# A change to a kernel

A Trainium2 kernel in raw Bass. Each change is traced through the code before it is run; then its result is given, and at the end why.

## The inputs

From the reference program:

~~~python
D_MODEL = 1024
BATCH = 1
SEQ = 256
DEPTH = 2
CHUNK = 64
Q_BLOCK = 128
P_DIM = 256
MLA_HEADS = 8
MLA_NOPE = 64
MLA_ROPE = 32
MLA_V = 64
Q_LORA = 256
KV_LORA = 256
ROPE_BASE = 10000.0
SB_HEADS = 8
SB_DIM = 64
FOX_HEADS = 16
FOX_DIM = 64
D_FF = ((-(-8 * D_MODEL // 3)) + 255) // 256 * 256
DEEPNORM_ALPHA = (2.0 * DEPTH) ** 0.25
DEEPNORM_BETA = (8.0 * DEPTH) ** -0.25
N_EVEN = (DEPTH + 1) // 2
N_ODD = DEPTH // 2
IN_A = Q_LORA + KV_LORA + MLA_ROPE
IN_B = 3 * SB_HEADS * SB_DIM
IN_C = 3 * FOX_HEADS * FOX_DIM + FOX_HEADS
MIX_A = MLA_HEADS * MLA_V + SB_HEADS * SB_DIM
MIX_C = FOX_HEADS * FOX_DIM
DEPTH_2 = 1
D_MIX = D_MODEL
RET_HEADS = 4
RET_DK = 128
RET_DV = 128
RET_CHUNK = 128
NSA_HEADS = 8
NSA_KV_GROUPS = 2
NSA_HPG = NSA_HEADS // NSA_KV_GROUPS
NSA_DH = 64
CMP_LEN = 32
CMP_STRIDE = 16
CMP_HID = 256
SEL_BLOCK = 64
SEL_TOPN = 16
WINDOW = 512
FORCED_SCORE = 1e9
ROPE_THETA = 10000.0
PEER_HEADS = 8
PEER_NKEYS = 128
PEER_TOPK = 16
PEER_DQ = 256
def setup_inputs(seed=0):
    out = dict(first_inputs(seed))
    for name, value in second_inputs(seed + 1).items():
        if name != "x":
            out[name + "_2"] = value
    return out
def setup_inputs(seed=0):
    import zlib
    import numpy as np
    out = dict(_drawn_inputs(seed))
    spreads = {}
    factors = {'a_q_norm': 8.0,
     'a_kv_norm': 8.0,
     'ple_b_gate': 8.0,
     'b_ada_2': 3.448,
     'g_norm_mix_2': 8.0,
     'pe_cmp_k_2': 8.0,
     'pe_cmp_v_2': 8.0,
     'w_cmp_k1_2': 3.569,
     'b_cmp_k1_2': 8.0,
     'w_cmp_k2_2': 3.546,
     'b_cmp_v1_2': 40.966,
     'g_norm_ffn_2': 7.647,
     'g_norm_final_2': 7.789}
    for name, (base, spread) in spreads.items():
        noise = np.random.default_rng([zlib.crc32(name.encode()), seed]).standard_normal(out[name].shape)
        drawn = base * np.exp(spread * noise) if base else spread * noise
        out[name] = __import__('jax').numpy.asarray(drawn.astype(out[name].dtype))
    for name, factor in factors.items():
        out[name] = (out[name] * factor).astype(out[name].dtype)
    return out
~~~

## The kernel

This version passes the check below. Parts that the changes do not touch are left out, as marked.

~~~python
from contextlib import ExitStack
import numpy as np
import concourse.bass as bass
from concourse import mybir
F32 = mybir.dt.float32
F32R = mybir.dt.float32r
U32 = mybir.dt.uint32
ALU = mybir.AluOpType
ACT = mybir.ActivationFunctionType
AX = mybir.AxisListType
ENG = mybir.EngineType
P = 128
S = 256
NT = S // P
D = 1024
KD = D // P
HALF = 512
# ... lines 18 to 21 left out
DH = 64
# ... lines 23 to 28 left out
CMPH = 256
NE = 128
PH = 8
TOPK = 16
FIRST = 36
TB = 4
ROUTES = S // TB
LEAD = FIRST + ROUTES
RING = 3
AHEAD = 3
BODY = 2 * RING
PIECE = 1024
BIG = 1.0e30
TINY = float(np.finfo(np.float32).tiny)
KEEP = {}
EARLY = {}
# ... lines 45 to 64 left out
    def did(self, instruction):
        instruction.then_inc(self.sem, 1)
        self.n += 1
        return (self.sem, self.n)
    def wait(self, *results):
        for r in results:
            if r is None:
                continue
            sem, value = r
            if self.seen.get(id(sem), 0) < value:
                self.e.wait_ge(sem, value)
                self.seen[id(sem)] = value
def build(nc, a, out):
# ... lines 78 to 80 left out
    T, C, V, G = pe.e, act.e, dve.e, pool.e
    lanes = (pe, act, dve, pool)
    base = ExitStack()
    def barrier(who=lanes):
        for lane in who:
            lane.wait(*[(o.sem, o.n) for o in lanes if o.n], used_to_now())
    def release():
        barrier((act, dve, pool))
    def sb(stack, name, shape, dt=F32):
        return stack.enter_context(nc.sbuf_tensor(name, shape, dt))
    def load(engine, dst, src, name):
        sem = nc.alloc_semaphore(f"ld_{name}")
        engine.dma_start(dst, src).then_inc(sem, 16)
        return (sem, 16)
    banks = base.enter_context(nc.psum_tensor("bank", [P, 8 * HALF], F32))
    bank = [banks[:, i * HALF:(i + 1) * HALF] for i in range(8)]
# ... lines 97 to 100 left out
    xh, xl = xs[:, :, 0, :], xs[:, :, 1, :]
    ring = [sb(base, f"ring{i}", [P, PIECE]) for i in range(RING)]
    wh = [sb(base, f"wh{i}", [P, PIECE], F32R) for i in range(AHEAD)]
    wl = [sb(base, f"wl{i}", [P, PIECE], F32R) for i in range(AHEAD)]
    mod = sb(base, "mod", [P, 6 * KD])
    gains = sb(base, "gains", [P, 2 * KD])
    nhalf = sb(base, "nhalf", [P, 4])
    ident = keep[:, slice(*KEEP["ident"])]
    iota = keep[:, slice(*KEEP["iota"])]
    ones = keep[:, slice(*KEEP["ones"])]
    def vcol(name, k=0, n=1):
        return vec[:, VEC[name][0] + k:VEC[name][0] + k + n]
# ... lines 113 to 116 left out
    s_low = nc.alloc_semaphore("piece_low")
    s_used = nc.alloc_semaphore("piece_used")
    def load_piece(slot, q):
        src = stream[bass.ds(q, 1)].rearrange("a p n -> (a p) n")
        sp.dma_start(ring[slot][:, :], src).then_inc(landed[slot], 16)
    pos = {"q": 0}
    def used_to_now():
        return (s_used, pos["q"]) if pos["q"] else None
    def split_high(q, i=None):
        s, rounds = (0, 0) if i is None else (i * BODY, i * (BODY // RING))
        slot = q % RING
        C.wait_ge(landed[slot], rounds * 16 + 16 * (q // RING + 1))
        if q >= AHEAD:
            C.wait_ge(s_used, s + (q - AHEAD + 1))
        C.activation(wh[q % AHEAD][:, :], ring[slot][:, :], ACT.Copy).then_inc(s_high, 1)
    def split_low(q, i=None, low=V):
        s = 0 if i is None else i * BODY
        slot = q % RING
        low.wait_ge(s_high, s + (q + 1))
        low.tensor_tensor(wl[q % AHEAD][:, :], ring[slot][:, :], wh[q % AHEAD][:, :],
                          ALU.subtract).then_inc(s_low, 1)
# ... lines 138 to 142 left out
    def first_split(q):
        C.wait_ge(landed[q], 16)
        C.activation(wh[q][:, 0:HALF], ring[q][:, 0:HALF], ACT.Copy).then_inc(s_half, 1)
        C.activation(wh[q][:, HALF:PIECE], ring[q][:, HALF:PIECE], ACT.Copy).then_inc(s_high, 1)
        V.wait_ge(s_half, q + 1)
        V.tensor_tensor(wl[q][:, 0:HALF], ring[q][:, 0:HALF], wh[q][:, 0:HALF], ALU.subtract).then_inc(s_half_low, 1)
        V.wait_ge(s_high, q + 1)
        V.tensor_tensor(wl[q][:, HALF:PIECE], ring[q][:, HALF:PIECE], wh[q][:, HALF:PIECE], ALU.subtract).then_inc(s_low, 1)
    def piece_ops(q, s, products):
        if q >= AHEAD or s:
            T.wait_ge(s_low, s + (q + 1))
        else:
            T.wait_ge(s_half_low, q + 1)
        products(wh[q % AHEAD], wl[q % AHEAD]).then_inc(s_used, 1)
    held = {"from": None, "late": None}
    def step(products, low=V, hold=False, meantime=None, late=False):
# ... lines 159 to 174 left out
    def held_pieces():
        return range(held["from"], pos["q"])
    def issued():
        return [(o.sem, o.n) for o in lanes if o.n] + [used_to_now()]
    def held_over(late=0):
        n = len(held_pieces()) + late
        held["from"] = None
        for _ in range(n):
            ada_step()
    def mm3(o, left, right, start, stop, low=None):
        T.matmul(o, left[0], right[0], start=start, stop=False, skip_group_check=True)
        T.matmul(o, left[0], right[1], start=False, stop=False, skip_group_check=True)
# ... lines 187 to 208 stand in the diff
                    T.wait_ge(s_low, pos["q"] + 1)
                k, ts, cs = ks[kk], slice(t * P, (t + 1) * P), slice(kk * HALF, (kk + 1) * HALF)
                last = mm3(dst[t], (left[0][:, k, ts], left[1][:, k, ts]), (h[:, cs], l[:, cs]), k == 0, k == nk - 1, low)
# ... lines 212 to 217 stand in the diff
    def project(left, nk, dst, width=HALF, need=no_need, hold=False, by_token=False, behind={}, hold_from=None, late=False):
        if width == HALF:
            for j in range(nk // 2):
                done = two_k(dst, j, nk, left, need_x if left[0] is xh else need,
                             hold and 2 * j + 2 == nk or hold_from is not None and j >= hold_from, by_token and 2 * j + 2 == nk, late=late and 2 * j + 4 == nk)
                if j in behind:
                    behind[j]()
            return done
        def products(h, l):
            for k in range(nk):
                for t in range(NT):
                    ts = slice(t * P, (t + 1) * P)
                    last = mm3(dst[t], (left[0][:, k, ts], left[1][:, k, ts]),
                               (h[:, k * width:(k + 1) * width], l[:, k * width:(k + 1) * width]), k == 0, k == nk - 1)
            return last
        return step(products)
    def feature_piece(dst, low=V):
        def products(h, l):
# ... lines 236 to 246 left out
    def ada_now():
# ... lines 248 to 253 left out
        if n >= 1:
# ... lines 255 to 257 left out
            ada["done"].append(dve.did(V.tensor_tensor_reduce(
                out=t[:, :], in0=t[:, :], in1=ada["silu_c"][:, :], scale=1.0, scalar=0.0,
                op0=ALU.mult, op1=ALU.add, accum_out=mod[:, m:m + 1])))
        ada["next"] = n + 1
    def keep_running(b, n):
# ... lines 263 to 321 stand in the diff
    uid = [0]
    def name(s):
        uid[0] += 1
# ... lines 325 to 331 left out
    def token_scale(st, t, stats_done):
        V.wait_ge(*stats_done)
        m = dve.did(V.bn_aggr(ln_mv[:, t, :], st[:, t, :, :].rearrange("p c s -> p (c s)")))
        V.wait_ge(*m)
# ... lines 336 to 344 stand in the diff
        V.wait_ge(*r0)
        nb = dve.did(V.scalar_tensor_tensor(ln_nbias[:, :], ln_mv[:, 0, 0:1], -1.0, ln_rstd[:, 0:1], ALU.mult, ALU.mult))
        C.wait_ge(*nb)
        n0 = []
# ... lines 349 to 367 stand in the diff
        V.wait_ge(*squared)
        if n > 1:
            m = dve.did(V.tensor_reduce(sv0[:, :], ss[:, :, 0:n], AX.X, ALU.add))
            V.wait_ge(*m)
            src = sv0[:, :]
        rms["first"] = dve.did(V.tensor_scalar(sv0[:, :], src, 1.0 / D, 1e-6, ALU.mult, ALU.add))
        rms["powers"] = {}
    def rms_token(ss, n, t, squared):
        V.wait_ge(*rms["first"])
        V.wait_ge(*squared)
        e = dve.did(V.scalar_tensor_tensor(rms["sv"][:, t:t + 1], ss[:, t, n:n + 1], 1.0 / D, rms["sv0"][:, t:t + 1],
                                           ALU.mult, ALU.add))
        G.wait_ge(*e)
        rms["powers"][t] = pool.did(G.tensor_tensor(rms["rr"][:, t:t + 1], rms["sv"][:, t:t + 1], nhalf[:, 0:1], ALU.pow))
# ... lines 382 to 386 left out
    def rope(dst, src, cos, sin, h, d, scope_tiles, ready, free=None):
# ... lines 388 to 394 left out
        dve.wait(*ready, free)
# ... lines 396 to 400 left out
    def values(o_banks, col, dv, w, v):
        T.matmul(o_banks[0][:, col:col + dv], w[:, 0:P], v[0], start=True, stop=True, skip_group_check=True)
        T.matmul(o_banks[1][:, col:col + dv], w[:, P:2 * P], v[0], start=True, stop=False, skip_group_check=True)
        return T.matmul(o_banks[1][:, col:col + dv], w[:, 2 * P:3 * P], v[1], start=False, stop=True,
                        skip_group_check=True)
    def head_region(b, h):
        return b[:, (h // 2 % 2) * S:(h // 2 % 2 + 1) * S]
    def apart(v, ts, lo=0, n=None):
# ... lines 409 to 411 left out
    def value_pair(v, s, h):
        c0 = h * P - (h % 2) * DH
        return v[:, s, c0:c0 + P]
    def values_T(o, w, v, first=True, last=True):
        T.matmul(o, v[0], w[:, 0:S], start=first, stop=False, skip_group_check=True)
# ... lines 417 to 423 stand in the diff
        hi = act.did(C.activation(xh[:, 2 * j:2 * j + 2, :], src, ACT.Copy))
        dve.wait(hi)
        operand["ready"][j] = dve.did(V.tensor_tensor(xl[:, 2 * j:2 * j + 2, :], src, xh[:, 2 * j:2 * j + 2, :],
                                                      ALU.subtract))
    def softmax_stream(units, mask, scale, scores, turns, outs, taken, give, masked, fill, opened=None, closing=None,
# ... lines 429 to 435 left out
        sums = sb(scope, f"{n}_sum", [P, len(units), NT])
        rec = sb(scope, f"{n}_rec", [P, len(units), NT])
        expd, normed, turned, moved, valued = {}, {}, {}, {}, {}
        def normalise(u):
# ... lines 440 to 446 left out
            first, second = pr[u % 3][:, 0:P], pr[u % 3][:, P:384]
# ... lines 448 to 453 left out
        for st in range(len(units) + 3):
            u = st
            if u < len(units):
                _, q, k, v, gate, _, _, ready = units[u]
                b = scores[u % 2]
                pe.wait(masked.get(u - 2), *ready())
                T.matmul(b[:, 0:P], q[:, 0:P], k[:, 0:P], start=True, stop=True, skip_group_check=True)
                scored = pe.did(T.matmul(b[:, P:3 * P], q[:, P:2 * P], k, start=True, stop=True,
                                         skip_group_check=True))
# ... lines 463 to 469 left out
                act.wait(mn, turned.get(u - 3))
# ... lines 471 to 473 left out
                expd[u] = act.did(C.activation(pr[u % 3][:, P:384], sc[u % 2][:, P:384], ACT.Exp,
                                               bias=nm[:, u, 1:2], scale=-1.0, accum_out=sums[:, u, 1:2]))
# ... lines 476 to 478 left out
            if 0 <= u < len(units):
                b = turns[u % 2]
                pe.wait(*normed[u], moved.get(u - 2))
# ... lines 482 to 484 left out
                lane = dve if u % 2 else act
                lane.wait(turned[u], valued.get(u - 2))
# ... lines 487 to 495 left out
            if 0 <= u < len(units):
                h, _, _, v, _, first, last_of_head, _ = units[u]
# ... lines 498 to 509 left out
    def pair_turn(dst, src, ready, banks, scale=1.0, lane=None):
        done = {}
        for j in range(len(src) // 2):
            b = banks[j % len(banks)]
            pe.wait(*ready, done.get(j - len(banks)))
# ... lines 515 to 530 left out
    def cst(nm_, lo=0, n=None):
# ... lines 532 to 539 left out
    xt_f = sb(layers, "x_feature_major", [P, KD, S])
# ... lines 541 to 552 left out
    with sp.Fori(1, pieces // RING) as i:
        for u in range(RING):
            sp.wait_ge(s_low, RING * i + (u - RING + 1))
            load_piece(u, RING * i + u)
    for q in range(pieces - pieces % RING, pieces):
        sp.wait_ge(s_low, q - RING + 1)
# ... lines 559 to 565 left out
    for j in range(KD // 2):
        js = slice(2 * j, 2 * j + 2)
        act.wait(ld_xt[j])
        hi = act.did(C.activation(xh[:, js, :], xt_f[:, js, :], ACT.Copy))
        dve.wait(hi)
        operand["ready"].append(dve.did(V.tensor_tensor(xl[:, js, :], xt_f[:, js, :], xh[:, js, :], ALU.subtract)))
# ... lines 572 to 575 left out
    def load_behind(used, dst, src, nm_):
        G.wait_ge(s_used, used)
        return load(G, dst, src, nm_)
    def load_tables(used, first, after):
        lo, hi = EARLY[first][0], EARLY[after][0] if after else EARLY["_size"]
# ... lines 581 to 583 left out
    def mixer_a():
# ... lines 585 to 598 left out
        ss = sb(scope, "c_ss", [P, 2 * NT])
# ... lines 600 to 611 left out
        pool.wait(operand["ready"][KD // 2 - 1])
# ... lines 613 to 636 left out
        for lane in lanes:
# ... lines 638 to 648 left out
        normed = []
# ... lines 650 to 658 left out
        turned = []
# ... lines 660 to 671 left out
        hi = act.did(C.activation(ch[:, :, :], cT, ACT.Copy))
# ... lines 673 to 743 left out
        for lane in (pe, dve):
# ... lines 745 to 749 left out
        mixed, masked, scored, spz, cum, left, weighed, valued = {}, {}, {}, {}, {}, {}, {}, {}
# ... lines 751 to 765 left out
        def sb_left(h):
# ... lines 767 to 770 left out
            C.wait_ge(*left[h])
            act.wait(valued.get(h - 2))
            weighed[h] = act.did(C.activation(wz[h % 2][:, :], az[h % 2][:, :], ACT.Exp))
        def sb_values(h):
            T.wait_ge(*weighed[h])
            if h % 4 == 0:
                pe.wait(operand["ready"][2 + h // 4 - 1] if h else sb_value["in"])
# ... lines 778 to 781 left out
        def fill(st):
# ... lines 783 to 789 left out
            if st < NH:
                pe.wait(left.get(st - 2), sb_value["in"] if st else None)
# ... lines 792 to 804 left out
        V.wait_ge(s_low, out_first + 3 + AHEAD)
# ... lines 806 to 808 left out
    def mixer_c(st, norm):
# ... lines 810 to 827 left out
        def give(j, b, done):
            src = b[:, :].rearrange("p (a t) -> p a t", a=2)
            C.wait_ge(*done)
            hi = act.did(C.activation(mh[:, 2 * j:2 * j + 2, :], src, ACT.Copy))
            V.wait_ge(*hi)
            return dve.did(V.tensor_tensor(ml[:, 2 * j:2 * j + 2, :], src, mh[:, 2 * j:2 * j + 2, :], ALU.subtract))
        def v_piece(c, half, b):
            def products(h, l):
                for kk in range(4):
                    k = 4 * half + kk
                    need_x(k)
                    for t in range(NT):
                        ts = slice(t * P, (t + 1) * P)
# ... lines 841 to 850 left out
        def head_piece(kind, m, b):
            dst = qT if kind == "q" else kT
# ... lines 853 to 858 left out
        def out_piece(g, j):
# ... lines 860 to 865 left out
            mixed[g] = two_k(b, j, KD, (mh, ml), lambda k: pe.wait(split_mix[k // 2]), hold=j == KD // 2 - 1, by_token=last)
# ... lines 867 to 937 left out
        before_norm = issued()
        norm(first_token["done"], mixed[1], bank[0:2])
        for lane in (act, dve, pool):
            lane.wait(*before_norm)
        inner.close()
        scope.close()
    def ffn(st, scope, layer):
# ... lines 945 to 948 left out
        s_silu = nc.alloc_semaphore(f"silu_done{layer}")
        s_gate = nc.alloc_semaphore(f"gate_steps{layer}")
        q0 = pos["q"]
        def wide(g, k, h, l):
            ks = slice(k * P, (k + 1) * P)
            def both_parts(stop):
                return T.matmul(g[:, :], h[:, ks], xs[:, k, :, :].rearrange("p a t -> p (a t)"), start=k == 0, stop=stop,
                                skip_group_check=True)
            def high_part(stop):
                return T.matmul(g[:, 0:S], l[:, ks], xh[:, k, :], start=False, stop=stop, skip_group_check=True)
            if k % 2:
                high_part(False)
                return both_parts(k == KD - 1)
            both_parts(False)
# ... lines 963 to 985 stand in the diff
            n15 = 0 if i is None else i * 15
            s = 0 if i is None else i * BODY
            q = q0 + 2 * u
            ga, gb = bank[u % 3], bank[3 + u % 3]
            for piece, g in ((0, ga), (1, gb)):
# ... lines 991 to 993 left out
                def products(h, l, g=g):
# ... lines 995 to 1004 left out
                if piece == 0:
                    C.wait_ge(s_used, s + (q + 1))
# ... lines 1007 to 1013 left out
            C.wait_ge(s_used, s + (q + 2))
# ... lines 1015 to 1027 left out
            V.tensor_tensor(lrow, hf[u % 3][:, :], hrow, ALU.subtract).then_inc(s_gate, 1)
# ... lines 1029 to 1062 left out
        sums = [bank[6], bank[7], bank[1], bank[4]]
# ... lines 1064 to 1070 left out
    LAST = [bank[0], bank[2], bank[3], bank[5]]
# ... lines 1072 to 1075 left out
    def ple(scope, layer, p_in, product0, ss):
        u = sb(scope, f"ple_u{layer}", [P, NT, D])
        sig, done, ready = {}, {}, []
# ... lines 1079 to 1084 left out
        def gated(g, t, y, between=None):
            gs = slice(g * HALF, (g + 1) * HALF)
            V.wait_ge(*sig[t, g])
            V.wait_ge(*y)
            m = dve.did(V.tensor_tensor(u[:, t, gs], u[:, t, gs], PROJS[g][t][:, :], ALU.mult))
            if between:
                between()
            V.wait_ge(*m)
            done[t, g] = dve.did(V.tensor_tensor(x[:, t, gs], x[:, t, gs], u[:, t, gs], ALU.add))
# ... lines 1094 to 1107 left out
        def split_half(g, turned):
            his = []
            for j in range(2):
                src = LAST[2 * g + j][:, :].rearrange("p (a t) -> p a t", a=2)
                js = slice(4 * g + 2 * j, 4 * g + 2 * j + 2)
                C.wait_ge(*turned[j])
# ... lines 1114 to 1135 left out
        if layer == 0:
            split_half(0, turn_half(0))
        else:
            s_ = square(0, 1)
        y = two_k(GATES[1], 3, KD, (xh, xl), need_x, hold=True, by_token=True)
# ... lines 1141 to 1147 stand in the diff
            gated(1, 0, first_token["done"])
            gated(1, 1, y1)
# ... lines 1150 to 1164 stand in the diff
        V.wait_ge(*ada["done"][-1])
        mb = dve.did(V.tensor_tensor(mod[:, :], mod[:, :], vcol("b_ada", 0, 6 * KD), ALU.add))
        V.wait_ge(*mb)
        V.scalar_tensor_tensor(gains[:, 0:KD], mod[:, KD:2 * KD], 1.0, vcol("g_mix", 0, KD), ALU.add, ALU.mult)
        V.scalar_tensor_tensor(gains[:, KD:2 * KD], mod[:, 4 * KD:5 * KD], 1.0, vcol("g_ffn", 0, KD), ALU.add, ALU.mult)
# ... lines 1170 to 1173 left out
    for layer in range(2):
        ada["of"] = (0, 1)
        scope = ExitStack()
        st = sb(scope, f"stats_mix{layer}", [P, NT, 2, 6])
        sb(scope, f"align_mix{layer}", [P, 40])
        def norm1(first, y, src, layer=layer, st=st):
            if layer == 0:
                dve.wait(later["rows"])
            else:
# ... lines 1183 to 1190 stand in the diff
            mixer_a()
            ada["of"] = (0, 1)
            dve.wait(later["x"])
# ... lines 1194 to 1200 stand in the diff
        scope = ExitStack()
        st = sb(scope, f"stats{layer}", [P, NT, 2, 6])
        sb(scope, f"align{layer}", [P, 40])
        first, y, sums, p_in = ffn(st, scope, layer)
        product = {}
        def meanwhile():
            product["ple"] = ple_product(0, p_in)
# ... lines 1208 to 1214 stand in the diff
        if layer == 0:
            release()
            scope.close()
    def rms_operand(which, src, banks, dst, tmp):
        rr, r = rms["rr"], rms["powers"]
        C.wait_ge(*r[0])
# ... lines 1221 to 1239 stand in the diff
        return d_
    def row_of(row, dg, ready):
        T.wait_ge(*ready)
# ... lines 1243 to 1257 left out
    ss2 = sb(scope, "rms_ss2", [P, NT, 24])
    inner = ExitStack()
    QC = 256
# ... lines 1261 to 1273 left out
    kTz = {n: sb(inner, f"kT_{n}", [P, 2, 2, S]) for n in ("ks", "kw")}
# ... lines 1275 to 1305 left out
    for n in ("ks", "kw"):
        kz_zero = pool.did(G.memset(kTz[n][:, :, :, :], 0.0))
    V.memset(nh8[:, :], -0.5)
    for n in ("kc", "vc"):
        V.memset(shifted[n][DH:P, :, S - 1:S], 0.0)
# ... lines 1311 to 1327 stand in the diff
        return quarter(b, (xh, xl), 4, need_x)
    def by_token(b):
        return b[:, :].rearrange("p (t c) -> p t c", t=NT)
    def rope_quarter(n, b, h, d, kind, y):
        hd = d // 2
        src = by_token(b)[:, :, 0:h * d].rearrange("p t (h d) -> p t h d", h=h)
# ... lines 1334 to 1347 left out
        added[n] = added["last"] = pool.did(G.tensor_tensor(rot[r][:, :, :].rearrange("p t c -> p (t c)"), rtab[0][:, :],
                                                            rtab[1][:, :], ALU.add))
    def turn_quarter(n, r, b, dst, free):
        pe.wait(added[n], free)
        for kk in range(2):
# ... lines 1353 to 1357 left out
    def turn_key(n, b, ready, free):
        pe.wait(ready, free)
# ... lines 1360 to 1366 left out
    def turn_shifted(n, b, ready, free):
        pe.wait(ready, free)
# ... lines 1369 to 1377 left out
    def turn_key_apart(n, b, ready, free):
        pe.wait(ready, free)
# ... lines 1380 to 1408 left out
    def windows_low(n):
        V.wait_ge(*added["high", n])
# ... lines 1411 to 1446 left out
    quarter(bank[6], (xh, xl), 0, need_x, meantime=lambda y: windows_low("vc"))
# ... lines 1448 to 1452 left out
        last = T.transpose(bank[5][:, S + t * 32:S + t * 32 + 3 * NH], gt_f[:, t * P:(t + 1) * P], ident[0:3 * NH, 0:3 * NH])
# ... lines 1454 to 1461 left out
    def give(j, b, done):
        src = b[:, :].rearrange("p (a t) -> p a t", a=2)
        C.wait_ge(*done)
        hi = act.did(C.activation(mh[:, 2 * j:2 * j + 2, :], src, ACT.Copy))
        V.wait_ge(*hi)
        split_mix[j] = dve.did(V.tensor_tensor(ml[:, 2 * j:2 * j + 2, :], src, mh[:, 2 * j:2 * j + 2, :], ALU.subtract))
        return split_mix[j]
    def cmp_piece(n, i, b):
        if i == 0:
            pe.wait(added["win", n])
        def products(h, l):
# ... lines 1473 to 1576 left out
    def closing(g):
        pe.wait(cmp_in["turned"], cmp_in["v"])
# ... lines 1579 to 1625 left out
        copied["gated", c] = dve.did(V.tensor_tensor(rmix[:, :, gs], rmix[:, :, gs], rg[:, :, gs], ALU.mult))
    def ret_turn(c):
        b = bank[5 + c]
        T.wait_ge(*copied["gated", c])
        for kk in range(2):
# ... lines 1631 to 1639 left out
    def out_piece(g, half, free=None, by_token=False, meantime=None):
        pe.wait(free)
        return quarter(outs_of[g], (mh, ml), 4 * half, lambda k: pe.wait(split_mix[k // 2]), by_token, meantime)
# ... lines 1643 to 1759 left out
    def square_quarter(g, t, ready):
        gs = slice(g * QC, (g + 1) * QC)
        C.wait_ge(*ready)
        act.wait(squared.get((g - 2, t)))
        c0 = g % 2 * QC
# ... lines 1765 to 1769 left out
            for t in range(NT):
                square_quarter(g - 1, t, summed[g - 1])
    out_piece(3, 0)
# ... lines 1773 to 1778 stand in the diff
    m = dve.did(V.tensor_tensor(resid[1][:, 0, :], outs_of[3][0][:, 0:QC], ga1[:, gs], ALU.mult))
    V.wait_ge(*m)
    xd = dve.did(V.tensor_tensor(x[:, 0, gs], x[:, 0, gs], resid[1][:, 0, :], ALU.add))
# ... lines 1782 to 1792 stand in the diff
    xg = sb(scope, "x_gained", [P, KD, S])
    rms_operand(1, x, bank[4:8], xn, xg)
    release()
# ... lines 1796 to 1798 left out
    WA = sb(peer, "weighted", [P, NE, S])
# ... lines 1800 to 1823 left out
    q0 = pos["q"] + 2 * PH
    def down(q, s, u, n, first=False):
        if not first:
            T.wait_ge(s_gelu, n + (u - 2))
        def products(h, l):
# ... lines 1829 to 1835 left out
    def down_wide(q, s, v, n):
        T.wait_ge(s_gelu, n + (v - 2))
        b = bank[4 + v % 3]
        def products(h, l):
            for k in range(KD):
                ks = slice(k * P, (k + 1) * P)
                def both_parts(stop):
                    return T.matmul(b[:, :], h[:, ks], xs[:, k, :, :].rearrange("p a t -> p (a t)"), start=k == 0, stop=stop,
                                    skip_group_check=True)
# ... lines 1845 to 1859 left out
    def lead_tile(u, i):
# ... lines 1861 to 1863 left out
        C.wait_ge(s_used, n + (q0 + u + 1))
        row = WA[:, u, :] if i is None else WA[:, bass.ds(n + u, 1), :].rearrange("p a t -> p (a t)")
        C.activation(row, bank[4 + u % 3][:, 0:S], ACT.Gelu_apprx_tanh).then_inc(s_gelu, 1)
    top = {}
    moved, scored, copied = {}, {}, {}
    QB = [bank[0], bank[1], bank[7]]
# ... lines 1870 to 1890 stand in the diff
        return (s_used, q + 2)
    for st in range(2 * PH + 3):
        ph = st
        if ph == 0:
            pair_done = feature_pair([QB[0][:, 0:S], QB[1][:, 0:S]])
        elif 2 <= ph < 2 * PH:
            pe.wait(moved.get(ph - 3))
            if ph == 2:
                G.wait_ge(s_low, pos["q"] + AHEAD)
# ... lines 1900 to 1948 left out
    for lo, n_a, n_b in ((0, 1, 16), (1, 3, 8), (4, 4, 4), (8, 8, 1)):
# ... lines 1950 to 1965 left out
    also = bank[0][:, 0:S]
# ... lines 1967 to 2014 left out
    def turn_route(n_, src, ready, dst):
        pe.wait(ready)
# ... lines 2017 to 2058 left out
    def route_copy(g):
        lo = FIRST + min(g + 1, ROUTES - 1)
        C.wait_ge(s_wp, g + 1)
        C.activation(WA[:, lo:NE, TB * g:TB * g + TB], by_tile(g)[:, lo:NE, :], ACT.Copy).then_inc(s_wc, 1)
    def route_multiply(g):
        hi = FIRST + min(g + 1, ROUTES - 1)
        dst = WA[:, 0:hi, TB * g:TB * g + TB]
        V.wait_ge(s_wc, g + 1)
        V.wait_ge(s_gelu, hi)
        V.tensor_tensor(dst, dst, by_tile(g)[:, 0:hi, :], ALU.mult).then_inc(s_wm, 1)
    def late_whole(g):
        C.wait_ge(s_used, q1 + g + 1)
# ... lines 2071 to 2143 left out
    def weigh(q, s, u, n, first=False):
# ... lines 2145 to 2153 left out
    def parts(u, n, used, s, last=False):
        if used is not None:
            V.wait_ge(s_used, s + used)
        high, low = two_parts(u, last)
# ... lines 2158 to 2161 left out
    def up(q, s, u, n, last=False):
        T.wait_ge(s_parts, n * 2 + (2 * u + 2))
        plain = isinstance(n, int)
        high, low = two_parts(u, last)
# ... lines 2166 to 2183 left out
        weigh(q, s, u, n, first=i is None and u < 3)
# ... lines 2185 to 2209 left out
        high, low = two_parts(u, True)
        h, l = wh[q % AHEAD], wl[q % AHEAD]
        ts, gs = slice(t * P, (t + 1) * P), slice(g * HALF, (g + 1) * HALF)
# ... lines 2213 to 2222 left out
        up(q, n, u, n, last=i is not None or v > 0)
# ... lines 2224 to 2252 left out
    ss = WA[:, 8, 0:2 * NT].rearrange("p (t g) -> p t g", t=NT)
    sv, rr = WA[:, 9, 0:2 * NT].rearrange("p (t g) -> p t g", t=NT), WA[:, 10, 0:NT]
    grow = ring[g_slot]
    scaled, xd, squared, gained, power = {}, {}, {}, {}, {}
# ... lines 2257 to 2270 left out
        gained[t, g] = lane.did(lane.e.tensor_tensor(xg[:, t, half(g)], x[:, t, half(g)], grow[:, half(g)], ALU.mult))
# ... lines 2272 to 2288 left out
        store(t, g, act.did(C.activation(own, own, ACT.Copy, scale=rr[:, t:t + 1])))
# ... lines 2290 to 2411 left out
    k2, v2 = g["w_cmp_k2_2"][0], g["w_cmp_v2_2"][0]
# ... lines 2413 to 2434 left out
~~~

## The check

Each version is built for the chip and then run in the instruction-level simulator with its race detector on. The run must end, and the outputs must be finite and agree with the reference within bounds. A version can fail by a data race, a semaphore race, a deadlock, NaN or inf, wrong values, a read of memory that it has not written, or a refusal by the build. The simulator fills memory that was never written with NaN and refuses most reads of bytes that still belong to an earlier tile.

## Change 1, to the kernel above

~~~diff
--- before.py
+++ after.py
@@ -187,22 +187,35 @@
         if low:
             pe.wait(low)
         return T.matmul(o, left[1], right[0], start=False, stop=stop, skip_group_check=True)
-    operand = {"ready": [], "first": None}
+    operand = {"ready": [], "high": None, "low": None, "fresh": False}
     def need_x(k):
-        if k == 0 and operand["first"]:
-            pe.wait(operand["first_high"], operand["first"])
+        if operand["low"]:
+            pe.wait(operand["high"][k], operand["low"][k])
         elif operand["ready"]:
             pe.wait(operand["ready"][k // 2])
     first_token = {}
     def two_k(dst, j, nk, left, need, hold=False, by_token=False, meantime=None, late=False):
+        def first_blocks(h, l):
+            for k in range(2):
+                cs = slice(k * HALF, (k + 1) * HALF)
+                pe.wait(operand["high"][k])
+                for t in range(NT):
+                    ts = slice(t * P, (t + 1) * P)
+                    T.matmul(dst[t], xh[:, k, ts], h[:, cs], start=k == 0, stop=False, skip_group_check=True)
+                    T.matmul(dst[t], xh[:, k, ts], l[:, cs], start=False, stop=False, skip_group_check=True)
+                pe.wait(operand["low"][k])
+                for t in range(NT):
+                    ts = slice(t * P, (t + 1) * P)
+                    last = T.matmul(dst[t], xl[:, k, ts], h[:, cs], start=False, stop=False, skip_group_check=True)
+            return last
         def products(h, l):
             ks = (2 * j, 2 * j + 1)
             for a_, b_ in ((0, 0), (0, 1), (1, 0), (1, 1)):
                 t, kk = (a_, b_) if by_token else (b_, a_)
                 low = None
-                if left[0] is xh and ks[kk] == 0 and operand["first"]:
-                    pe.wait(operand["first_high"])
-                    low = operand["first"]
+                if left[0] is xh and operand["low"]:
+                    pe.wait(operand["high"][ks[kk]])
+                    low = operand["low"][ks[kk]]
                 else:
                     need(ks[kk])
                 if pos["q"] < AHEAD and (t, kk) == (0, 1):
@@ -212,6 +225,9 @@
                 if by_token and t == 0 and kk == 1:
                     first_token["done"] = pe.did(last)
             return last
+        if left[0] is xh and operand["fresh"]:
+            operand["fresh"] = False
+            products = first_blocks
         return step(products, hold=hold, meantime=meantime, late=late)
     def no_need(k):
         pass
@@ -263,59 +279,82 @@
         for _ in range(n):
             T.matmul(b[:, 0:P], ident, iota, start=True, stop=True, skip_group_check=True)
     def turn_halves(src, dst_banks, first, second):
-        out = []
-        for t, normed in ((0, first), (1, second)):
-            for k in range(KD):
-                pe.wait(normed[k // 4])
-                last = T.transpose(dst_banks[k // 2][:, (k % 2) * S + t * P:(k % 2) * S + (t + 1) * P],
-                                   src[:, t, k * P:(k + 1) * P], ident)
-                if t == 1 and k % 2:
-                    out.append(pe.did(last))
+        out = [None] * 4
+        for g in range(2):
+            for t, normed in ((0, first), (1, second)):
+                pe.wait(normed[g])
+                for k in (0, 2, 1, 3):
+                    c0, f0 = k // 2 * S + t * P, (4 * g + k) * P
+                    last = T.transpose(dst_banks[2 * g + k % 2][:, c0:c0 + P], src[:, t, f0:f0 + P], ident)
+                    if t == 1 and k >= 2:
+                        out[2 * g + k % 2] = pe.did(last)
         return out
-    def split_banks(banks, turned, gain, bias, tmp, lows):
-        operand["ready"] = []
-        highs = []
+    def split_banks(banks, turned, gain, bias, tmp, soon=None, high=None, later_low=None, by_pool=None):
+        highs = operand["high"] = [None] * KD
+        lows = operand["low"] = [None] * KD
+        operand["ready"], operand["fresh"] = [], True
+        def block(k):
+            return banks[k // 4 * 2 + k % 2][:, k % 4 // 2 * S:(k % 4 // 2 + 1) * S]
+        def gained_by_dve(k, dst):
+            return dve.did(V.tensor_scalar(dst, block(k), gain(k), bias(k), ALU.mult, ALU.add))
+        def high_by_act(k, gained=None):
+            if gained is None:
+                gained = act.did(C.activation(tmp[:, k, :], block(k), ACT.Identity, bias=bias(k), scale=gain(k)))
+            C.wait_ge(*gained)
+            highs[k] = act.did(C.activation(xh[:, k, :], tmp[:, k, :], ACT.Copy))
+        def low_by(lane, k, *made):
+            for m in (highs[k],) + made:
+                lane.e.wait_ge(*m)
+            lows[k] = lane.did(lane.e.tensor_tensor(xl[:, k, :], tmp[:, k, :], xh[:, k, :], ALU.subtract))
+        if by_pool is not None:
+            in_turn(by_pool, G)
+            split_low(by_pool, low=G)
+        dve.wait(turned[0])
+        highs[0] = gained_by_dve(0, xh[:, 0, :])
+        v0 = gained_by_dve(0, tmp[:, 0, :])
+        act.wait(turned[1])
+        high_by_act(1)
+        high_by_act(3)
+        low_by(dve, 0, v0)
+        if by_pool is None:
+            low_by(pool, 1)
+        else:
+            low_by(dve, 1)
+        v2 = gained_by_dve(2, tmp[:, 2, :])
+        high_by_act(2, v2)
+        low_by(pool, 3)
+        if high is not None:
+            split_high(high)
+        if soon is not None:
+            in_turn(soon)
+            split_low(soon)
+            low_by(dve, 2)
+        dve.wait(turned[2])
+        v4 = gained_by_dve(4, tmp[:, 4, :])
+        if soon is None:
+            low_by(dve, 2)
+        V.wait_ge(*v4)
+        highs[4] = dve.did(V.tensor_copy(xh[:, 4, :], tmp[:, 4, :]))
+        act.wait(turned[3])
+        high_by_act(5)
+        low_by(dve, 4)
+        if later_low is not None:
+            in_turn(later_low)
+        v6 = gained_by_dve(6, tmp[:, 6, :])
+        low_by(pool, 5)
+        if later_low is not None and soon is not None:
+            split_low(later_low)
+        high_by_act(6, v6)
+        high_by_act(7)
+        low_by(dve, 6)
+        low_by(pool, 7)
+        if later_low is not None and soon is None:
+            split_low(later_low)
         late = 0 if held["late"] is None else 1
-        for j in range(len(banks) + 1):
-            if j == 0:
-                dve.wait(turned[0])
-                g = dve.did(V.tensor_scalar(tmp[:, 0, :], banks[0][:, 0:S], gain(0), bias(0), ALU.mult, ALU.add))
-                C.wait_ge(*g)
-                g1 = act.did(C.activation(tmp[:, 1, :], banks[0][:, S:2 * S], ACT.Identity, bias=bias(1), scale=gain(1)))
-                V.wait_ge(*g)
-                h = operand["first_high"] = dve.did(V.tensor_copy(xh[:, 0, :], tmp[:, 0, :]))
-                V.wait_ge(*h)
-                operand["first"] = dve.did(V.tensor_tensor(xl[:, 0, :], tmp[:, 0, :], xh[:, 0, :], ALU.subtract))
-                C.wait_ge(*g1)
-                highs.append((act.did(C.activation(xh[:, 1, :], tmp[:, 1, :], ACT.Copy)), None))
-            elif j < len(banks):
-                k = 2 * j
-                dve.wait(turned[j])
-                g = dve.did(V.tensor_scalar(tmp[:, k, :], banks[j][:, 0:S], gain(k), bias(k), ALU.mult, ALU.add))
-                act.wait(g)
-                g = act.did(C.activation(tmp[:, k + 1, :], banks[j][:, S:2 * S], ACT.Identity, bias=bias(k + 1),
-                                         scale=gain(k + 1)))
-                act.wait(g)
-                src = tmp[:, k:k + 2, :]
-                highs.append((act.did(C.activation(xh[:, 2 * j:2 * j + 2, :], src, ACT.Copy)), src))
-            if j > 0:
-                i = j - 1
-                hi, src = highs[i]
-                V.wait_ge(*hi)
-                if i == 0:
-                    lo = dve.did(V.tensor_tensor(xl[:, 1, :], tmp[:, 1, :], xh[:, 1, :], ALU.subtract))
-                else:
-                    lo = dve.did(V.tensor_tensor(xl[:, 2 * i:2 * i + 2, :], src, xh[:, 2 * i:2 * i + 2, :], ALU.subtract))
-                operand["ready"].append(lo)
-                if i in lows:
-                    q = held["from"] + lows.index(i)
-                    if held["late"] is not None:
-                        V.wait_ge(s_low, held["late"] + 1)
-                        held["late"] = None
-                    split_low(q + AHEAD)
-                    if q + 1 < pos["q"]:
-                        split_high(q + 1 + AHEAD)
+        held["late"] = None
         held_over(late)
+    def in_turn(q, low=V):
+        low.wait_ge(s_low, q)
     def rsqrt(dst, src, eps_added):
         pool.wait(eps_added)
         return pool.did(G.tensor_tensor(dst, src, nhalf[:, 0:src.shape[1]], ALU.pow))
@@ -336,9 +375,18 @@
         e = dve.did(V.tensor_scalar(ln_var[:, t:t + 1], ln_mv[:, t, 1:2], 1e-5, None, ALU.add))
         G.wait_ge(*e)
         return pool.did(G.tensor_tensor(ln_rstd[:, t:t + 1], ln_var[:, t:t + 1], nhalf[:, 0:1], ALU.pow))
-    def layer_norm(z, st, first, y, src, turn_banks, g, b, lows, meanwhile=None):
+    def layer_norm(z, st, first, y, src, turn_banks, g, b, meanwhile=None):
+        q, n = held["from"] + AHEAD, len(held_pieces())
+        if not meanwhile:
+            split_high(q)
+        if held["late"] is not None:
+            in_turn(held["late"], G)
+            split_low(held["late"], low=G)
+        elif n > 1:
+            in_turn(q, G)
+            split_low(q, low=G)
+            split_high(q + 1)
         r0 = token_scale(st, 0, residual_half(z, st, 1, 0, first, src[0]))
-        split_high(held["from"] + AHEAD)
         if meanwhile:
             meanwhile()
         s1 = residual_half(z, st, 1, 1, y, src[1])
@@ -349,19 +397,18 @@
         for gs in (slice(0, HALF), slice(HALF, D)):
             n0.append(act.did(C.activation(z[:, 0, gs], z[:, 0, gs], ACT.Identity, bias=ln_nbias[:, 0:1],
                                            scale=ln_rstd[:, 0:1])))
+        if meanwhile:
+            split_high(q)
         r1 = token_scale(st, 1, s1)
-        if held["late"] is not None:
-            split_low(held["late"], low=G)
         V.wait_ge(*r1)
         n1 = []
         for gs in (slice(0, HALF), slice(HALF, D)):
             n1.append(dve.did(V.tensor_scalar(z[:, 1, gs], z[:, 1, gs], ln_mv[:, 1, 0:1], ln_rstd[:, 1:2],
                                               ALU.subtract, ALU.mult)))
-        if -1 in lows:
-            split_low(held["from"] + AHEAD)
-            split_high(held["from"] + 1 + AHEAD)
         turned = turn_halves(z, turn_banks, n0, n1)
-        split_banks(turn_banks, turned, lambda k: vcol(g, k), lambda k: vcol(b, k), xt_f, lows)
+        split_banks(turn_banks, turned, lambda k: vcol(g, k), lambda k: vcol(b, k), xt_f,
+                    soon=q if meanwhile else None, high=q + 1 if meanwhile else None,
+                    later_low=q + 1 if meanwhile or held["late"] is None else q)
     rms = {"sv0": sb(base, "rms_sv0", [P, NT]), "sv": sb(base, "rms_sv", [P, NT]), "rr": sb(base, "rms_rr", [P, NT])}
     def rms_begin(ss, n, squared):
         sv0, src = rms["sv0"], ss[:, :, 0]
@@ -417,7 +464,7 @@
         return T.matmul(o[:, P:S], v[1], w[:, S:384], start=False, stop=last, skip_group_check=True)
     def new_operand():
         operand["ready"] = [None] * (KD // 2)
-        operand["first"] = None
+        operand["high"] = operand["low"] = None
     def deliver(j, b, done):
         src = b[:, :].rearrange("p (a t) -> p a t", a=2)
         act.wait(done)
@@ -963,23 +1010,22 @@
             return high_part(k == KD - 1)
         def products_side_by_side():
             T.wait_ge(s_low, q0 + 2)
-            pe.wait(operand["first_high"])
-            for piece in range(2):
-                g = bank[3 * piece][:, 0:S]
-                for part in (wh, wl):
-                    T.matmul(g, part[(q0 + piece) % AHEAD][:, 0:P], xh[:, 0, :], start=part is wh, stop=False,
-                             skip_group_check=True)
-            need_x(0)
-            for piece in range(2):
-                T.matmul(bank[3 * piece][:, S:2 * S], wh[(q0 + piece) % AHEAD][:, 0:P], xl[:, 0, :], start=False, stop=False,
-                         skip_group_check=True)
-            for k in range(1, KD):
-                need_x(k)
-                for piece in range(2):
-                    h, l = wh[(q0 + piece) % AHEAD], wl[(q0 + piece) % AHEAD]
-                    last = wide(bank[3 * piece], k, h, l)
-                    if k == KD - 1:
-                        last.then_inc(s_used, 1)
+            for pair in ((0, 1), (3, 2), (4, 5), (6, 7)):
+                for k in pair:
+                    ks = slice(k * P, (k + 1) * P)
+                    pe.wait(operand["high"][k])
+                    for piece in range(2):
+                        for part in (wh, wl):
+                            T.matmul(bank[3 * piece][:, 0:S], part[(q0 + piece) % AHEAD][:, ks], xh[:, k, :],
+                                     start=k == 0 and part is wh, stop=k == KD - 1 and part is wl, skip_group_check=True)
+                for k in pair:
+                    ks = slice(k * P, (k + 1) * P)
+                    pe.wait(operand["low"][k])
+                    for piece in range(2):
+                        last = T.matmul(bank[3 * piece][:, S:2 * S], wh[(q0 + piece) % AHEAD][:, ks], xl[:, k, :],
+                                        start=False, stop=k == KD - 1, skip_group_check=True)
+                        if k == KD - 1:
+                            last.then_inc(s_used, 1)
         def tile(u, i):
             n3 = 0 if i is None else i * 3
             n9 = 0 if i is None else i * 9
@@ -1141,7 +1187,7 @@
         gate_sum(1, 0, first_token["done"])
         y1 = ple_product(1, p_in)
         T.wait_ge(*done[1, 0])
-        keep_running(LAST[2] if layer == 0 else LAST[0], 9 if layer == 0 else 16)
+        keep_running(LAST[2] if layer == 0 else LAST[0], 9 if layer == 0 else 13)
         gate_sum(1, 1, y)
         if layer == 0:
             split_high(held["from"] + AHEAD)
@@ -1150,15 +1196,17 @@
             split_high(held["from"] + 1 + AHEAD)
             split_half(1, turn_half(1))
             operand["ready"] = ready
-            operand["first"] = None
+            operand["high"] = operand["low"] = None
             for q in held_pieces():
                 split_low(q + AHEAD)
             held_over()
         else:
             rms_begin(ss, 1, s_)
+            split_high(held["from"] + AHEAD)
             gated(1, 0, first_token["done"])
             s0 = square(1, 0)
-            gated(1, 1, y1, lambda: rms_token(ss, 1, 0, s0))
+            gated(1, 1, y1)
+            rms_token(ss, 1, 0, s0)
             rms_token(ss, 1, 1, square(1, 1))
     def conditioning():
         assert ada["next"] > 6 * KD
@@ -1183,8 +1231,8 @@
                 dve.wait(later["rows0"], later["rows1"])
             if layer == 0:
                 dve.wait(idled)
-            keep_running(bank[4], 19)
-            layer_norm(z, st, first, y, src, bank[4:8], f"ln1_g{layer}", f"ln1_b{layer}", (3,) if layer == 0 else (-1, 3))
+            keep_running(bank[4], 13 if layer == 0 else 18)
+            layer_norm(z, st, first, y, src, bank[4:8], f"ln1_g{layer}", f"ln1_b{layer}")
         if layer == 1:
             mixer_c(st, norm1)
         else:
@@ -1194,7 +1242,7 @@
             y = project((xh, xl), KD, bank[0:2])
             for t in range(NT):
                 residual_half(z, st, 0, t, y, bank[t])
-            y = project((xh, xl), KD, bank[2:4], hold=True, by_token=True)
+            y = project((xh, xl), KD, bank[2:4], hold=True, by_token=True, late=True)
             norm1(first_token["done"], y, bank[2:4])
         scope.close()
         ada["of"] = (0, 1)
@@ -1208,7 +1256,7 @@
             keep_running(bank[3], 6 if layer else 2)
         if layer == 1:
             dve.wait(later["rows23"], later["rows4"])
-        layer_norm(z, st, first, y, sums[2:4], sums, f"ln2_g{layer}", f"ln2_b{layer}", (0, 1), meanwhile)
+        layer_norm(z, st, first, y, sums[2:4], sums, f"ln2_g{layer}", f"ln2_b{layer}", meanwhile)
         ada["of"] = (0, 1)
         ss = sb(scope, f"rms_ss{layer}", [P, NT, 4])
         ple(scope, layer, p_in, product["ple"], ss)
@@ -1221,19 +1269,20 @@
         n0 = []
         for gs in (slice(0, HALF), slice(HALF, D)):
             n0.append(act.did(C.activation(dst[:, 0, gs], src[:, 0, gs], ACT.Copy, scale=rr[:, 0:1])))
-        split_high(held["from"] + AHEAD)
         V.wait_ge(*r[1])
         n1 = []
         for gs in (slice(0, HALF), slice(HALF, D)):
             n1.append(dve.did(V.tensor_scalar(dst[:, 1, gs], src[:, 1, gs], rr[:, 1:2], None, ALU.mult)))
         if which:
-            keep_running(banks[0], 20)
+            keep_running(banks[0], 13)
+        else:
+            G.wait_ge(*n1[1])
         turned = turn_halves(dst, banks, n0, n1)
-        if not which:
-            keep_running(bank[6], 16)
         shift = 3 * KD if which else 0
+        q = held["from"] + AHEAD
         split_banks(banks, turned, lambda k: gains[:, which * KD + k:which * KD + k + 1],
-                    lambda k: mod[:, shift + k:shift + k + 1], tmp, (0, 1) if which == 0 else (3,))
+                    lambda k: mod[:, shift + k:shift + k + 1], tmp, high=q if which else q + 1,
+                    later_low=q if which else q + 1, by_pool=None if which else q)
     def diagonals(dg, col):
         for k in range(KD):
             d_ = dve.did(V.tensor_scalar(dg[:, k, :], ident, mod[:, col + k:col + k + 1], None, ALU.mult))
@@ -1311,17 +1360,39 @@
     read, added, turned_in = {}, {}, {}
     def quarter(b, left, k0, need, by_token=False, meantime=None):
         two_banks = isinstance(b, tuple)
+        def first_blocks(h, l):
+            for pair in ((0, 1), (3, 2)):
+                for k in pair:
+                    pe.wait(operand["high"][k])
+                    for t in range(NT):
+                        for part in (h, l):
+                            T.matmul(b[:, t * QC:(t + 1) * QC], xh[:, k, t * P:(t + 1) * P], part[:, k * QC:(k + 1) * QC],
+                                     start=k == 0 and t == 0 and part is h, stop=False, skip_group_check=True)
+                for k in pair:
+                    pe.wait(operand["low"][k])
+                    for t in range(NT):
+                        last = T.matmul(b[:, t * QC:(t + 1) * QC], xl[:, k, t * P:(t + 1) * P], h[:, k * QC:(k + 1) * QC],
+                                        start=False, stop=False, skip_group_check=True)
+            return last
         def products(h, l):
             for n_ in range(8):
                 t, kk = (n_ // 4, n_ % 4) if by_token else (n_ % 2, n_ // 2)
-                need(k0 + kk)
                 k, ts, cs = k0 + kk, slice(t * P, (t + 1) * P), slice(kk * QC, (kk + 1) * QC)
+                low = None
+                if left[0] is xh and operand["low"]:
+                    pe.wait(operand["high"][k])
+                    low = operand["low"][k]
+                else:
+                    need(k)
                 dst = b[t][:, 0:QC] if two_banks else b[:, t * QC:(t + 1) * QC]
                 last = mm3(dst, (left[0][:, k, ts], left[1][:, k, ts]), (h[:, cs], l[:, cs]),
-                           k == 0 and (t == 0 or two_banks), k == KD - 1)
+                           k == 0 and (t == 0 or two_banks), k == KD - 1, low)
                 if by_token and t == 0 and kk == 3:
                     first_token["done"] = pe.did(last)
             return last
+        if left[0] is xh and operand["fresh"]:
+            operand["fresh"] = False
+            products = first_blocks
         return step(products, hold=by_token, meantime=meantime)
     def both(b):
         quarter(b, (xh, xl), 0, need_x)
@@ -1773,6 +1844,7 @@
     for t in range(NT):
         s_ = square_quarter(2, t, summed[2])
     rms_begin(ss2, 3, s_)
+    before_norm = issued()
     y = out_piece(3, 1, by_token=True)
     gs = slice(3 * QC, D)
     V.wait_ge(*first_token["done"])
@@ -1782,11 +1854,12 @@
     s0 = square_quarter(3, 0, xd)
     V.wait_ge(*y)
     m = dve.did(V.tensor_tensor(resid[1][:, 1, :], outs_of[3][1][:, 0:QC], ga1[:, gs], ALU.mult))
-    rms_token(ss2, 3, 0, s0)
     V.wait_ge(*m)
     xd = dve.did(V.tensor_tensor(x[:, 1, gs], x[:, 1, gs], resid[1][:, 1, :], ALU.add))
+    rms_token(ss2, 3, 0, s0)
     rms_token(ss2, 3, 1, square_quarter(3, 1, xd))
-    release()
+    for lane in (act, dve, pool):
+        lane.wait(*before_norm)
     stream_scope.close()
     inner.close()
     xn = sb(scope, "x_normed", [P, NT, D])
@@ -1870,21 +1943,22 @@
     def feature_pair(dst):
         q = pos["q"]
         T.wait_ge(s_low, q + 2)
-        pe.wait(operand["first_high"])
-        for i in range(2):
-            for part in (wh, wl):
-                T.matmul(dst[i], part[(q + i) % AHEAD][:, 0:P], xh[:, 0, :], start=part is wh, stop=False, skip_group_check=True)
-        need_x(0)
-        for i in range(2):
-            T.matmul(dst[i], wh[(q + i) % AHEAD][:, 0:P], xl[:, 0, :], start=False, stop=False, skip_group_check=True)
-        for k in range(1, KD):
-            need_x(k)
-            for i in range(2):
-                h, l = wh[(q + i) % AHEAD], wl[(q + i) % AHEAD]
-                last = mm3(dst[i], (h[:, k * P:(k + 1) * P], l[:, k * P:(k + 1) * P]), (xh[:, k, :], xl[:, k, :]),
-                           k == 0, k == KD - 1)
-                if k == KD - 1:
-                    last.then_inc(s_used, 1)
+        for pair in ((0, 1), (3, 2), (4, 5), (6, 7)):
+            for k in pair:
+                ks = slice(k * P, (k + 1) * P)
+                pe.wait(operand["high"][k])
+                for i in range(2):
+                    for part in (wh, wl):
+                        T.matmul(dst[i], part[(q + i) % AHEAD][:, ks], xh[:, k, :], start=k == 0 and part is wh, stop=False,
+                                 skip_group_check=True)
+            for k in pair:
+                ks = slice(k * P, (k + 1) * P)
+                pe.wait(operand["low"][k])
+                for i in range(2):
+                    last = T.matmul(dst[i], wh[(q + i) % AHEAD][:, ks], xl[:, k, :], start=False, stop=k == KD - 1,
+                                    skip_group_check=True)
+                    if k == KD - 1:
+                        last.then_inc(s_used, 1)
         pos["q"] = q + 2
         split(q + AHEAD)
         split(q + 1 + AHEAD)
~~~

### Trace

1. Hunks in order.
 - `operand`, `need_x`, `two_k`: per-block `high`/`low` results, a one-shot `fresh` flag, and `first_blocks`.
 - `turn_halves`, `split_banks`: new transpose order and PSUM layout, splits over DVE, ACT and Pool, and `in_turn` on `s_low`.
 - `layer_norm`: moves `split_high`/`split_low` of held pieces.
 - `new_operand`: resets the new keys `high` and `low`.
 - `products_side_by_side`: new block order on banks 0 and 3.
 - `ple`: `keep_running` count, an earlier `split_high`, `rms_token` moved.
 - `norm1`, `project(..., late=True)`, ln2 call: arguments.
 - `rms_operand`: `by_pool`, `high`, `later_low`.
 - `quarter`: `first_blocks`.
 - End of the mixer: `before_norm` replaces `release()`, and `rms_token` moves.
 - `feature_pair`: new order.

2. Layout. `turn_halves` writes local block k of group g to bank `2 * g + k % 2`, column `k // 2 * S + t * P`. `block(k)` reads `banks[k // 4 * 2 + k % 2]` at `k % 4 // 2 * S`. For k=0..7 the banks are 0,1,0,1,2,3,2,3 and the halves 0,0,1,1,0,0,1,1, which is the same map. With order (0, 2, 1, 3) and t=1 last, bank 0's last write is k=2 and bank 1's is k=3, and exactly those fill `out[0]` and `out[1]`; group 1 fills 2 and 3.

3. Can two engines meet in one bank? DVE reads blocks 0, 2, 4, 6 (banks 0 and 2 of the list); ACT reads 1, 3, 5, 7 from PSUM (banks 1 and 3). `high_by_act(2, v2)` and `(6, v6)` receive `gained`, so they read only `tmp`. Waits are `turned[0]`, `turned[2]` on DVE and `turned[1]`, `turned[3]` on ACT. For its lows Pool reads `tmp` and `xh`, and it never reads PSUM, which the Trainium skill's PSUM page forbids it. No collision arises here.

4. Does a transpose overwrite a residual source? In ln2 the targets are banks 6, 7, 1, 4, with banks 1 and 4 as sources. `n0` waits on `nb`, issued on DVE after the token-1 residual. Banks 1 and 4 are now written only in group 1, after `second[0]`. The new order is later than before, not earlier.

5. Data hazards in `split_banks`.
 - Block 0: DVE writes `xh[:, 0, :]` and `tmp[:, 0, :]` from the same expression; `low_by(dve, 0, v0)` waits on both.
 - Block 1 or 3: ACT waits on its own `gained`, then the low's engine waits on `highs[k]`.
 - Block 2 or 6: ACT waits on v2 or v6, and DVE waits on `highs`, which implies it.
 - Block 4: `V.wait_ge(*v4)`, copy, then `low_by(dve, 4)` waits on the copy.
 Old readers of `xh`/`xl` are on TensorE ahead of the transposes, and `turned` covers them. Pool now reads `tmp`; the printed consumers wait on every `low[k]` before the next transposes.

6. Order of `s_low`, layer 0 `norm1`. One piece is held; let from=F, q=F+3. `late=True` with `2 * j + 4 == nk` marks j=2, the piece before the held j=3, so late=F+2=q-1. Pool waits `s_low >= q-1`, then splits q-1 and makes it q. `later_low` is q because `held["late"]` is set; DVE waits `s_low >= q` and `s_high >= q+1`, given by the opening `split_high(q)`, which needs `s_used >= F+1`. Increments by different engines are ordered. The body of `step` is left out, but the removed `layer_norm` code already treated `late` as high done and low owed.

7. Layer 1 `norm1`. The old lows `(-1, 3)` imply two held pieces, no late. ACT splits q, Pool waits `s_low >= q` and splits it low, ACT does q+1 after `s_used >= F+2`, and DVE takes q+1 after `in_turn(q+1)`. All weights were on TensorE's queue already, so no cycle forms.

8. ln2: could `elif n > 1` fire with `meanwhile` and put `split_high(q+1)` ahead of q? `n` is taken before `meanwhile()`. The old lows (0, 1) count two held pieces at `split_banks` time, after `ple_product` has run inside `meanwhile`. In `ple` the same routine, called after a `hold=True` step, is followed by `split_high(held["from"] + 1 + AHEAD)`, so it contributes a held piece. Thus n is 1 at entry by that reading and the branch is skipped. Afterwards ACT does q after `n0`, q+1 after block 2; DVE does `in_turn(q)`, q, then `in_turn(q+1)`, q+1. The closing lines of `ffn` and `ple_product` are left out, so the count itself is inferred.

9. `rms_operand(0)`. `split_high(q)` now sits in `ple` before `gated`. Pool waits `s_low >= q` and takes low q; `high=q+1` on ACT; DVE waits `s_low >= q+1` before its own. Pool first waits on `n1[1]`, issued earlier on DVE, and the powers precede it. `rms_operand(1)`: `high=q`, `later_low=q`, one held piece. Both close.

10. Cross-engine cycle test in `split_banks`. ACT: 1, 3, 2 (needs v2), high, 5, 6 (needs v6), 7. DVE reaches v2 after low 0, and in the `by_pool` case after low 1, which needs only ACT's block 1. DVE reaches v6 after low 4 and `in_turn`. With `soon`, `split_low(later_low)` follows v6 and needs ACT's `split_high(high)`, issued before block 5. Pool needs highs 1, 3, 5, 7. No wait points backwards.

11. Accumulation flags. In `products_side_by_side` each bank gets one start, at k=0 with `wh`, on columns 0:S. The Trainium skill's PSUM page says a start clears the bits of the whole bank, so the k=0 `xl` product onto S:2S overwrites and later ones add. The products equal `wide`'s: h·xh and l·xh in the first half, h·xl in the second. `s_used` gets one increment per piece at k=7, the last of the last pair. In `quarter.first_blocks` the sole start is k=0, t=0, h; token 1's columns then overwrite. `two_k.first_blocks` starts once per token bank. `feature_pair` starts once per bank.

12. Can `fresh` fire on the wrong piece? After `norm1` the FFN does not clear it, but ln2 sets it again and the next `xh` consumer is the gate; after `rms_operand(0)` it is the first `quarter`, whose slices `k * QC` for k=0..3 fit k0=0. After `rms_operand(1)`, `feature_pair` ignores it. PLE layer 0 sets `high`/`low` to None and supplies `ready`, so `need_x` takes the other branch. The first gate call is left out; its j=0 is natural for a start at k=0.

13. Weakened `release()` before `xn` and `xg`. `before_norm` is taken before `out_piece(3, 1)`, so token 1's matmuls may still read `mh`/`ml`. Does ACT write `xn` too soon after only `r[0]`? ACT's queue is strict FIFO and already holds `square_quarter(3, 1, xd)`, with `C.wait_ge(*ready)` on token 1's `xd`; that followed `V.wait_ge(*y)`. So ACT is past all TensorE reads and the DVE reads of `resid[1]`. DVE waited on y itself, and its `xn` writes wait on `r[1]`, after ACT's last square. `xg` is written only after `turned`. Older work is covered by the three lane waits.

14. Weighing. The riskiest new access is ACT's write to `xn`, closed by `square_quarter(3, 1, xd)` ahead of it; next is the shared `s_low`, closed by `in_turn`. The left-out `step`, `ffn` end and first gate are the residual risk. No fault follows from the printed lines, so the forecast is a pass.

Verdict before the run: it passes the check (chance of passing: 80 in 100).

### Result

The version passed the check. It also gave the right result on a Trainium2 chip.

## Why change 1 passed

A near version failed with a semaphore race:

~~~text
SemaphoreRace: Pool (I-1473) increments semaphore 108:piece_low from 30 to 31 and is not ordered after SP (I-15894)'s wait for it >= 29, which can be met by DVE (I-1407) (incremented it to 29) and also by this update: on hardware the wait may pass after either.
~~~

From that version to this one:

~~~diff
--- before.py
+++ after.py
@@ -308,4 +308,5 @@
             lows[k] = lane.did(lane.e.tensor_tensor(xl[:, k, :], tmp[:, k, :], xh[:, k, :], ALU.subtract))
         if by_pool is not None:
+            in_turn(by_pool, G)
             split_low(by_pool, low=G)
         dve.wait(turned[0])
@@ -353,6 +354,6 @@
         held["late"] = None
         held_over(late)
-    def in_turn(q):
-        V.wait_ge(s_low, q)
+    def in_turn(q, low=V):
+        low.wait_ge(s_low, q)
     def rsqrt(dst, src, eps_added):
         pool.wait(eps_added)
@@ -380,6 +381,8 @@
             split_high(q)
         if held["late"] is not None:
+            in_turn(held["late"], G)
             split_low(held["late"], low=G)
         elif n > 1:
+            in_turn(q, G)
             split_low(q, low=G)
             split_high(q + 1)
~~~

The easiest place to break was `s_low`, one semaphore raised by both DVE and Pool (Pool already took the `held["late"]` split before the change, and now takes more) while SP's refill and TensorE read it as a count of pieces split in order.

Without `in_turn`, Pool's `split_low` waits only for `s_high`. For piece 30 that is 31, and the `split_high` behind it needs `s_used` at 28, so piece 27 is used and `s_low` is at least 28. Nothing shown orders Pool after DVE's split of piece 28. Pool's increment could therefore come early and itself make the count 29. SP's wait for 29 matches the refill for piece 31 (`q - RING + 1`), into slot 1, which piece 28 still occupies. SP could overwrite `ring[1]` while DVE reads it.

The message reports that pattern: DVE I-1407 reaches 29, and Pool I-1473's step from 30 to 31 can also meet the wait. Which Pool call it is, it does not say; the three differing call sites are the `by_pool` split and the two `layer_norm` splits.

`low.wait_ge(s_low, q)`, called with `G` ahead of each of these three Pool splits, makes Pool's increment follow the first q. The rule is the message's: a wait must not be satisfiable by another, unordered increment.

The trace in hindsight. Steps 6, 7 and 9 decided it: they walked the owner of each `s_low` increment there and found the `in_turn` wait ahead of each of those Pool splits; step 14 ranked that as a leading risk. The trace did not work out what an early Pool increment would release, such as SP's refill of the slot. Step 8's count of held pieces at ln2, step 7's count of two, and step 12's first gate call rested on left-out lines or on inference. The pass is consistent with them, and the check met no fault there. The one-start-per-bank flags of step 11 and the narrower waits before `xn` in step 13 also passed, and the chip gave the right result.

To carry over. When a change moves some increments of a counting semaphore to a second engine, check that each moved increment is ordered after every wait that it could help to meet, or after the increments which that wait counts (waiting for the count of all earlier ones is enough), and work out which refill or consumer an early increment would release.
